# A change to a kernel

A Trainium2 kernel in Tile for eight cores. Each change is traced through the code before it is run; then its result is given, and at the end why.

## The inputs

From the reference program:

~~~python
D_MODEL = 1024
BATCH = 1
SEQ = 1024
DEPTH = 1
SB_HEADS = 8
SB_HEAD_DIM = 128
SB_WIDTH = SB_HEADS * SB_HEAD_DIM
SB_BLOCK = 128
GDN_HEADS = 8
GDN_HEAD_DIM = 128
GDN_WIDTH = GDN_HEADS * GDN_HEAD_DIM
GDN_CONV = 4
GDN_CHUNK = 64
PEER_HEADS = 8
PEER_N_KEYS = 128
PEER_N_EXPERTS = PEER_N_KEYS * PEER_N_KEYS
PEER_D_KEY = 256
PEER_HALF = PEER_D_KEY // 2
PEER_TOPK = 16
PEER_TOKEN_BLOCK = 128
IN_WIDTH = 3 * SB_WIDTH + 3 * GDN_WIDTH + GDN_WIDTH + 2 * GDN_HEADS + 2 * D_MODEL
EPS = 1e-6
kernel_name = "hybrid_stickbreak_gdn_peer_block"
_drawn_inputs = setup_float32
def setup_float32(seed: int = 0) -> dict:
    key = jax.random.key(0)
    ks = jax.random.split(key, 20)
    f32 = jnp.float32
    nrm = lambda k, shape, scale: jax.random.normal(k, shape, f32) * scale
    gain = lambda k, shape: 1.0 + 0.02 * jax.random.normal(k, shape, f32)
    dt = jnp.exp(jax.random.uniform(ks[7], (DEPTH, GDN_HEADS), f32, np.log(1e-3), np.log(1e-1)))
    return {
        "x": jax.random.normal(ks[0], (BATCH, SEQ, D_MODEL), f32),
        "mix_norm_w": gain(ks[1], (DEPTH, D_MODEL)),
        "w_in": nrm(ks[2], (DEPTH, D_MODEL, IN_WIDTH), D_MODEL ** -0.5),
        "sb_q_norm_w": gain(ks[3], (DEPTH, SB_HEAD_DIM)),
        "sb_k_norm_w": gain(ks[4], (DEPTH, SB_HEAD_DIM)),
        "gdn_conv_w": nrm(ks[5], (DEPTH, GDN_CONV, 3 * GDN_WIDTH), GDN_CONV ** -0.5),
        "gdn_a_log": jnp.log(jax.random.uniform(ks[6], (DEPTH, GDN_HEADS), f32, 1.0, 16.0)),
        "gdn_dt_bias": dt + jnp.log(-jnp.expm1(-dt)),
        "gdn_out_norm_w": gain(ks[8], (DEPTH, GDN_HEAD_DIM)),
        "w_branch_sb": nrm(ks[9], (DEPTH, SB_WIDTH, D_MODEL), SB_WIDTH ** -0.5),
        "w_branch_gdn": nrm(ks[10], (DEPTH, GDN_WIDTH, D_MODEL), GDN_WIDTH ** -0.5),
        "w_out": nrm(ks[11], (DEPTH, D_MODEL, D_MODEL), D_MODEL ** -0.5),
        "ffn_norm_w": gain(ks[12], (DEPTH, D_MODEL)),
        "peer_w_q": nrm(ks[13], (DEPTH, D_MODEL, PEER_HEADS * PEER_D_KEY), D_MODEL ** -0.5),
        "peer_keys1": nrm(ks[14], (DEPTH, PEER_HEADS, PEER_N_KEYS, PEER_HALF), PEER_HALF ** -0.5),
        "peer_keys2": nrm(ks[15], (DEPTH, PEER_HEADS, PEER_N_KEYS, PEER_HALF), PEER_HALF ** -0.5),
        "peer_u": nrm(ks[16], (DEPTH, PEER_N_EXPERTS, D_MODEL), D_MODEL ** -0.5),
        "peer_v": nrm(ks[17], (DEPTH, PEER_N_EXPERTS, D_MODEL), PEER_TOPK ** -0.5),
    }
def setup_float32(seed=0):
    import zlib
    import numpy as np
    out = dict(_drawn_inputs(seed))
    spreads = {}
    factors = {'mix_norm_w': 2.896,
     'sb_q_norm_w': 7.777,
     'sb_k_norm_w': 7.49,
     'gdn_out_norm_w': 4.96,
     'ffn_norm_w': 24.874}
    for name, (base, spread) in spreads.items():
        noise = np.random.default_rng([zlib.crc32(name.encode()), seed]).standard_normal(out[name].shape)
        drawn = base * np.exp(spread * noise) if base else spread * noise
        out[name] = __import__('jax').numpy.asarray(drawn.astype(out[name].dtype))
    for name, factor in factors.items():
        out[name] = (out[name] * factor).astype(out[name].dtype)
    return out
def setup_inputs():
    return {k: jnp.asarray(v).astype(jnp.bfloat16) for k, v in setup_float32(0).items()}
~~~

## The kernel

This version passes the check below. Parts that the changes do not touch are left out, as marked.

~~~python
import numpy as np
import ml_dtypes
import concourse.bass as bass
import concourse.tile as tile
from concourse import mybir
from contextlib import ExitStack
F32 = mybir.dt.float32
F32R = mybir.dt.float32r
BF = mybir.dt.bfloat16
I32 = mybir.dt.int32
U32 = mybir.dt.uint32
A = mybir.ActivationFunctionType
ALU = mybir.AluOpType
AX = mybir.AxisListType
ET = mybir.EngineType
S = 1024
D = 1024
P = 128
C = 128
NCH = 8
EPS = 1e-6
GROUPS = [list(range(8))]
HYPER = [(0, 1, 16), (1, 1, 8), (2, 1, 5), (3, 1, 4), (4, 1, 3), (5, 3, 2), (8, 8, 1)]
NCAND = 50
LNEXP = "natural_log_exp_and_others"
def input_shard_spec():
    ax = ("core_a", "core_b", "hbm")
    return {
        "gdn_a_log": (None, ax),
        "gdn_dt_bias": (None, ax),
        "peer_u": (None, ax, None),
        "peer_v": (None, ax, None),
    }
def _consts():
    j = np.arange(P)[:, None]
    i = np.arange(P)[None, :]
    out = [np.eye(P), (j == 0) * np.ones((P, P)), (j == 64) * np.ones((P, P)), (i >= j) * 1.0,
           np.where(j >= i, -1.0, 0.0), -np.ones((P, P)), (i > j) * 1.0, np.ones((P, P))]
    for lev in range(7):
        s = 1 << lev
        m = ((i // (2 * s) == j // (2 * s)) & ((i // s) % 2 == 1) & ((j // s) % 2 == 0)) * 1.0
        out.append(m.T if lev else m)
    return np.stack(out, 1).astype(ml_dtypes.bfloat16)
class Region:
    def __init__(self, mem, lo, hi):
        self.mem, self.at, self.hi, self.rings = mem, lo * 1024, hi * 1024, {}
    def take(self, shape, dt):
        n = int(np.prod(shape[1:])) * (2 if dt == BF else 4)
        o = self.at
        self.at = (o + n + 31) // 32 * 32
        assert self.at <= self.hi, (self.at, self.hi)
        return o
    def tile(self, shape, dt, name, tag=None, ring=1):
        key = tag or name
        if key not in self.rings:
            self.rings[key] = [[self.take(shape, dt) for _ in range(ring)], 0]
        r = self.rings[key]
        o = r[0][r[1] % len(r[0])]
        r[1] += 1
        return self.mem.tile(shape, dt, name=name, tag=f"{name}_{o}", offset=o)
def kernel(tc, ins, outs, dbg=None):
# ... lines 62 to 64 left out
    def dump(name, ap):
        if dbg is not None and name in dbg:
            nc.gpsimd.dma_start(out=dbg[name][tuple(slice(None) for _ in ap.shape)], in_=ap)
    with ExitStack() as top:
        mem = top.enter_context(tc.sbuf_pool(name="mem", bufs=1))
        ps = top.enter_context(tc.psum_pool(name="ps", bufs=8))
        R = lambda lo, hi: Region(mem, lo, hi)
        def bank(dt=F32, n=512):
            return ps.tile([P, n], dt, name="bk", tag="bk")
        def exchange(dst, src, **kw):
            with tc.collective(replica_groups=GROUPS, shared_outs=[dst], sems=1) as cc:
                (sem,) = cc.sems
                inc = cc.remote_dma_broadcast_einops(dst, src, remote_sem=sem, **kw)
                cc.wait_inc(sem, 16, acquire=[dst])
        H = lambda hf: slice(hf * 512, hf * 512 + 512)
        ck = lambda ap: ap.rearrange("p (c t) -> p c t", t=C)
        top.enter_context(tc.manual_schedule(engines={ET.Activation, ET.SP, ET.PE, ET.DVE}))
        region_b = tc.manual_schedule(engines={ET.Pool})
        region_b.__enter__()
        P0, WD, PR = R(0, 14), R(14, 28), R(28, 62)
        XR = R(152, 198)
        WSC = R(126, 152)
        cst = nc.inline_tensor(_consts())
        cb = P0.tile([P, 15, P], BF, "cb")
        nc.sync.dma_start(out=cb[:, 0:1, :], in_=cst[:, 0:1, :])
        smr, smr2 = P0.tile([32, P], BF, "smr"), P0.tile([32, P], BF, "smr2")
        rows = lambda name: ins[name][0, :].rearrange("(k p) -> k p", p=P)
        ab16 = P0.tile([P, 8, 16], BF, "ab16")
        ad_r = P0.tile([P, 2], BF, "ad_r")
        xr = [XR.tile([P, D], BF, f"xr{t}") for t in range(8)]
        raws = {}
        order = [4096, 3072, 5120, 0, 1024, 2048, 6144]
        def load_w(off):
            raw = WSC.tile([P, 8, P], BF, "wraw", ring=3)
            nc.sync.dma_start(out=raw[:], in_=ins["w_in"][0, :, bass.ds(pid * P + off, P)].rearrange("(k p) c -> p k c", p=P))
            return raw
        ld_x = lambda eng, t: eng.dma_start(out=xr[t][:], in_=ins["x"][0, t * P:(t + 1) * P, :])
        ld_x(nc.scalar, 0)
        ld_x(nc.sync, 1)
# ... lines 104 to 114 left out
        for i, nm in enumerate(("gdn_a_log", "gdn_dt_bias")):
            nc.gpsimd.dma_start(out=ad_r[:, i:i + 1], in_=ins[nm][0:1, 0:1].to_broadcast([P, 1]), allow_slow_non_contiguous=True)
        for j in range(3):
            nc.gpsimd.dma_start(out=smr[8 + 4 * j:12 + 4 * j, :], in_=ins["gdn_conv_w"][0, :, bass.ds(pid * P + j * 1024, P)])
        nc.gpsimd.dma_start(out=smr2[0:8, :], in_=rows("ffn_norm_w"))
        for j, nm in enumerate(("sb_q_norm_w", "sb_k_norm_w", "gdn_out_norm_w")):
            nc.gpsimd.dma_start(out=smr2[8 + j:9 + j, :], in_=ins[nm][:, :])
        cf = P0.tile([P, 4, P], F32, "cf")
        selr = P0.tile([P, 2, P], F32R, "selr")
        onesr = P0.tile([P, P], F32R, "onesr")
        nonesr = P0.tile([P, P], F32R, "nonesr")
        idf, idb = cf[:, 0, :], cb[:, 0, :]
        nones, m_strict, onesb = cb[:, 5, :], cb[:, 6, :], cb[:, 7, :]
        lmask = lambda l: cb[:, 8 + l, :]
        eps = P0.tile([P, 1], F32, "eps")
        one = P0.tile([P, 1], F32, "one")
        nc.vector.memset(eps[:], EPS)
        nc.vector.memset(one[:], 1.0)
        nega = P0.tile([P, 1], F32, "nega")
        xoT = P0.tile([P, 8, P], BF, "xoT")
        sgT = WD.tile([P, 16, P], F32, "sgT")
        recvo = WD.tile([P, 8, P], BF, "recvo")
        recvg = WD.tile([P, 8, 2, P], BF, "recvg")
        qn = PR.tile([P, S], F32R, "qn")
        kn = PR.tile([P, S], F32R, "kn")
        vn = PR.tile([P, 8, P], BF, "vn")
        gqk = PR.tile([P, NCH, 2, C], F32R, "gqk")
        gv = PR.tile([P, S], F32R, "gv")
        zr = PR.tile([P, S], F32, "zr")
        gc = PR.tile([P, S], F32, "gc")
        beta = PR.tile([P, S], F32, "beta")
        nc.scalar.preload_act_table_set(LNEXP)
        XT = R(94, 126)
        xT = XT.tile([P, 8, S], F32R, "xT")
        LG = R(62, 94)
        MS = R(198, 206)
        ssq = P0.tile([P, 8], F32, "ssq")
        rs = P0.tile([P, 8], F32, "rs")
        rsb = MS.tile([P, S], F32, "rsb")
        nc.gpsimd.tensor_copy(cf[:, 0, :], idb)
        sm, sm2 = P0.tile([P, 8], F32, "sm"), P0.tile([P, 24], F32, "sm2")
        mw, cw = sm[:], sm2[:, 0:12].rearrange("p (j i) -> p j i", j=3)
        fw, qw, kw_, gow = sm2[:, 12:20], sm2[:, 20:21], sm2[:, 21:22], sm2[:, 22:23]
        ad = P0.tile([P, 2], F32, "ad")
        ab = P0.tile([P, 8, 2], BF, "ab")
        def load_x(t, on_act):
            b = bank(BF, 1024)
            for k in range(8):
                nc.tensor.transpose(b[:, k * P:(k + 1) * P], xr[t][:, k * P:(k + 1) * P], idb)
            (nc.scalar.copy if on_act else nc.vector.tensor_copy)(xT[:, :, t * P:(t + 1) * P], b[:].rearrange("p (k c) -> p k c", k=8))
        def sq_x(t):
            jk = WSC.tile([P, D], BF, "jk")
            nc.scalar.activation(out=jk[:], in_=xr[t][:], func=A.Square, accum_out=ssq[:, t:t + 1])
        def rs_of(hf):
            s4 = slice(hf * 4, hf * 4 + 4)
            nc.scalar.activation(out=rs[:, s4], in_=ssq[:, s4], func=A.Ln, scale=1.0 / D, bias=eps[:])
            nc.scalar.activation(out=rs[:, s4], in_=rs[:, s4], func=A.Exp, scale=-0.5)
        def rsb_of(hf):
            b = bank()
            for i in range(4):
                nc.tensor.matmul(b[:, i * P:(i + 1) * P], lhsT=rs[:, hf * 4 + i:hf * 4 + i + 1].to_broadcast([P, P]), rhs=idf, start=True, stop=True)
            nc.scalar.copy(rsb[:, H(hf)], b[:])
        def project(w, hf):
            b = bank()
            for k in range(8):
                nc.tensor.matmul(b[:], lhsT=w[:, k, :], rhs=xT[:, k, H(hf)], start=(k == 0), stop=(k == 7))
            return b
        def project_part(b, w, hf, ks):
            for k in ks:
                nc.tensor.matmul(b[:], lhsT=w[:, k, :], rhs=xT[:, k, H(hf)], start=(k == 0), stop=(k == 7))
        def conv_diag(j):
            dg = GP.tile([P, 4, P], F32R, "dg", ring=2)
            nc.gpsimd.tensor_tensor(out=dg[:], in0=idf.unsqueeze(1).to_broadcast([P, 4, P]), in1=cw[:, j, :].unsqueeze(2).to_broadcast([P, 4, P]), op=ALU.mult)
            return dg
        def scaled_w(off, pieces=1):
            raw = raws.pop(off)
            w = WSC.tile([P, 8, P], F32R, "wsc", ring=3)
            n = 8 // pieces
            for i in range(pieces):
                kk = slice(i * n, i * n + n)
                nc.gpsimd.tensor_tensor(out=w[:, kk], in0=raw[:, kk], in1=mw[:, kk].unsqueeze(2).to_broadcast([P, n, P]), op=ALU.mult)
            i = order.index(off) + 3
            if i < len(order):
                raws[order[i]] = load_w(order[i])
            return w
        GP = R(184, 198)
        HT = R(24, 28)
        ga = XR.tile([P, S], F32, "ga")
        ge = XR.tile([P, S], F32, "ge")
        G = XR.tile([P, S], F32R, "G")
        hTf = WSC.tile([P, 8, P], F32, "hTf")
        hTh = HT.tile([P, 8, P], BF, "hTh")
        ev = lambda dst, hf, b: nc.vector.tensor_tensor(out=dst, in0=b[:], in1=rsb[:, H(hf)], op=ALU.mult)
        def padded():
            gp = GP.tile([P, S + 4], F32R, "gp", ring=2)
            nc.gpsimd.memset(gp[:, 0:4].bitcast(F32), 0.0)
            return gp
        def ev_pad(gp, hf, b):
            ev(gp[:, 4 + hf * 512:4 + hf * 512 + 512], hf, b)
# ... lines 214 to 228 left out
        wab = WSC.tile([P, 8, P], F32R, "wsc", ring=3)
        for i in range(2):
            nc.gpsimd.tensor_tensor(out=wab[:, :, i * 64:(i + 1) * 64], in0=ab[:, :, i:i + 1].to_broadcast([P, 8, 64]), in1=mw.unsqueeze(2).to_broadcast([P, 8, 64]), op=ALU.mult)
        sq_x(4)
        load_x(6, False)
# ... lines 234 to 262 left out
        def conv(j, gp, dg, sl):
            for hf in range(2):
                b = bank()
                for i in range(4):
                    nc.tensor.matmul(b[:], lhsT=dg[:, i, :], rhs=gp[:, 1 + i + hf * 512:1 + i + hf * 512 + 512], start=(i == 0), stop=(i == 3))
                nc.scalar.activation(out=sl[:, H(hf)], in_=b[:], func=A.Silu)
        sl1, sl0 = LG.tile([P, S], F32, "sl1"), LG.tile([P, S], F32, "sl0")
# ... lines 270 to 282 left out
        rst = MS.tile([P, S], BF, "rst")
        nc.gpsimd.memset(rst[:], 1.0)
        nc.gpsimd.memset(ck(rst[:])[:, :, 0:1], 0.0)
        nc.vector.tensor_copy(cf[:, 1:4], cb[:, 1:4, :])
        nc.vector.tensor_copy(selr[:], cf[:, 1:3, :])
# ... lines 288 to 295 left out
        qraw, kraw = [LG.tile([P, S], F32, "qraw", ring=2) for _ in range(2)]
        vT = MS.tile([P, S], BF, "vT")
        def sb_ev(raw, w):
            for hf in range(2):
                ev(raw[:, H(hf)], hf, project(w, hf))
# ... lines 301 to 307 left out
        PB = R(152, 198)
        cols = PB.tile([P, 4, 8], F32, "cols")
        gb = PB.tile([16, C], F32, "gb")
# ... lines 311 to 315 left out
        def norm_sq(src, on_pool=False):
            sq = LG.tile([P, S], F32R, "sq", ring=2)
            if on_pool:
                nc.gpsimd.tensor_tensor(out=sq[:], in0=src, in1=src, op=ALU.mult)
            else:
                nc.scalar.activation(out=sq[:], in_=src, func=A.Square)
            return sq
        def norm(sq, src, dst, wcol, scale_in, view=lambda a: a):
            bs = [bank(), bank()]
            for hf in range(2):
                nc.tensor.matmul(bs[hf][:], lhsT=onesr[:], rhs=sq[:, H(hf)], start=True, stop=True)
            norm_tail(bs, src, dst, wcol, scale_in, view)
        def norm_r(bs, scale_in):
            r = norm_ln(bs, scale_in)
            nc.scalar.activation(out=r[:], in_=r[:], func=A.Exp, scale=-0.5)
            return r
        def norm_ln(bs, scale_in):
            r = LG.tile([P, S], F32, "rr", ring=2)
            for hf in range(2):
                nc.scalar.activation(out=r[:, H(hf)], in_=bs[hf][:], func=A.Ln, scale=scale_in, bias=eps[:])
            return r
        def norm_tail(bs, src, dst, wcol, scale_in, view=lambda a: a):
            r = norm_r(bs, scale_in)
            nc.vector.scalar_tensor_tensor(out=dst, in0=view(src), scalar=wcol, in1=view(r[:]), op0=ALU.mult, op1=ALU.mult)
        DT = PB.tile([P, 8, C], F32, "DT")
        egr = PB.tile([P, 8, C], F32, "egr")
        qe = PB.tile([P, 8, C], F32R, "qe")
# ... lines 343 to 354 left out
        DTb = PB.tile([P, 8, C], F32, "DTb")
# ... lines 356 to 361 left out
        wz = scaled_w(order[6])
        nc.gpsimd.tensor_tensor(out=DT[:], in0=DT[:], in1=cf[:, 3, :].unsqueeze(1).to_broadcast([P, 8, C]), op=ALU.mult)
        sq_k = norm_sq(kraw[:])
        bv0 = project(w_sbv, 0)
# ... lines 366 to 368 left out
        qws = P0.tile([P, 1], F32, "qws")
        att = PB.tile([P, 8, C], F32R, "att")
        nlt = PB.tile([P, 8, C], BF, "nlt")
        kbe = PB.tile([P, 8, P], F32R, "kbe")
        kwt = PB.tile([P, 8, P], F32R, "kwt")
        vb = PB.tile([P, 8, P], F32R, "vb")
        pair, kq = {}, {}
        def gdn_pair(g):
            b = pair[g] = bank()
            for i in range(4):
                c = g * 4 + i
                nc.tensor.matmul(b[:, i * C:(i + 1) * C], lhsT=gqk[:, c, 0, :], rhs=gqk[:, c, 0, :], start=True, stop=True)
        def gdn_nlt(g):
            cs = slice(g * 4, g * 4 + 4)
            nc.vector.scalar_tensor_tensor(out=nlt[:, cs, :], in0=ck(pair[g][:]), scalar=-1.0, in1=DTb[:, cs, :], op0=ALU.mult, op1=ALU.mult)
        def gdn_att(g):
            cs = slice(g * 4, g * 4 + 4)
            b = bank()
            for i in range(4):
                c = g * 4 + i
                nc.tensor.matmul(b[:, i * C:(i + 1) * C], lhsT=gqk[:, c, 0, :], rhs=gqk[:, c, 1, :], start=True, stop=True)
            nc.vector.tensor_tensor(out=att[:, cs, :], in0=ck(b[:]), in1=DT[:, cs, :], op=ALU.mult)
        nat = []
        def nat_mm(c2):
            if not nat:
                nat.append(bank())
            for i in range(2):
                c = c2 * 2 + i
                nc.tensor.matmul(nat[0][:, i * 256:i * 256 + P], lhsT=gqk[:, c, 0, :], rhs=idr, start=True, stop=True)
                nc.tensor.matmul(nat[0][:, i * 256 + P:(i + 1) * 256], lhsT=gv[:, c * C:(c + 1) * C], rhs=idr, start=True, stop=True)
        kk = lambda i: nat[0][:, i * 256:i * 256 + P]
        def nat_dve(c2):
            for i in range(2):
                c = c2 * 2 + i
                nc.vector.tensor_scalar(out=kbe[:, c, :], in0=kk(i), scalar1=cols[:, 2, c:c + 1], scalar2=None, op0=ALU.mult)
                nc.vector.tensor_scalar(out=vb[:, c, :], in0=nat[0][:, i * 256 + P:(i + 1) * 256], scalar1=cols[:, 1, c:c + 1], scalar2=None, op0=ALU.mult)
        def nat_act(c2):
            for i in range(2):
                c = c2 * 2 + i
                nc.scalar.mul(out=kwt[:, c, :], in_=kk(i), mul=DT[:, c, C - 1:C])
        PBS, MS2 = R(126, 152), R(198, 206)
        osb = PBS.tile([P, S], BF, "osb")
        geo = lambda c, j: (max(512 * c, P * j), 512 * (c + 1) - max(512 * c, P * j))
        sbs, zs_, obs, as_ = {}, {}, {}, {}
        def z_mm(c, j):
            t0, n = geo(c, j)
            z = zs_[c, j] = bank()
            nc.tensor.matmul(z[:, :n], lhsT=kn[:, j * P:(j + 1) * P], rhs=qn[:, t0:t0 + n], start=True, stop=True)
        def z_clip(c, j):
            t0, n = geo(c, j)
            zc = PBS.tile([P, 512], F32R, "zc", ring=4)
            nc.vector.tensor_scalar(out=zc[:, :n], in0=zs_[c, j][:, :n], scalar1=40.0, scalar2=None, op0=ALU.min)
            zs_[c, j] = zc
        def z_logs(c, j):
            t0, n = geo(c, j)
            zc = zs_[c, j]
            e = MS2.tile([P, 512], F32, "sbe", ring=2)
            sp = PBS.tile([P, 512], F32R, "sp", ring=4)
# ... lines 427 to 429 left out
            if t0 == P * j:
                nc.gpsimd.tensor_tensor(out=sp[:, :P], in0=sp[:, :P].bitcast(F32), in1=m_strict, op=ALU.mult)
            sbs[c, j] = (sp, zc[:, :n])
            if j:
                tl = tails[c, j - 1] = PBS.tile([P, 512], F32R, "tl", ring=4)
                if j == 4 * c + 3:
                    nc.gpsimd.tensor_copy(tl[:, :n], sp.bitcast(F32))
                else:
                    nn = geo(c, j + 1)[1]
                    nc.gpsimd.tensor_tensor(out=tl[:, n - nn:n], in0=sp[:, n - nn:n].bitcast(F32), in1=tails[c, j][:, :nn].bitcast(F32), op=ALU.add)
                    if nn < n:
                        nc.gpsimd.tensor_copy(tl[:, :n - nn], sp[:, :n - nn].bitcast(F32))
        tails = {}
        idr, ntri = selr[:, 0, :], selr[:, 1, :]
        nc.vector.tensor_copy(idr, idb)
        nc.vector.tensor_copy(ntri, cb[:, 4, :])
        def p_sum(c, j):
# ... lines 447 to 455 left out
            a = as_[c, j] = MS2.tile([P, 512], BF, "sba", ring=3)
            nc.scalar.activation(out=a[:, :n], in_=pb[:, :n], func=A.Exp)
            if t0 == P * j:
                nc.gpsimd.tensor_tensor(out=a[:, :P], in0=a[:, :P], in1=m_strict, op=ALU.mult)
        def p_out(c, j):
            nj = 4 * c + 4
            if j == nj - 1:
                obs[c] = bank()
            t0, n = geo(c, j)
            nc.tensor.matmul(obs[c][:, t0 - 512 * c:], lhsT=vn[:, j, :], rhs=as_[c, j][:, :n], start=(j == nj - 1), stop=(j == 0), skip_group_check=True)
            if j == 0:
                (nc.scalar.copy if c else nc.vector.tensor_copy)(osb[:, H(c)], obs[c][:])
        elast = PB.tile([P, 8, 1], F32, "elast")
        tps, ttps, Ts, TTs = {}, {}, {}, {}
        flat = lambda t: t[:].rearrange("p c t -> p (c t)")
        def solve_init(g):
            nl0 = PB.tile([P, 4, C], BF, f"nl{g}")
            nc.vector.tensor_tensor(out=nl0[:], in0=nlt[:, g * 4:g * 4 + 4, :], in1=lmask(0).unsqueeze(1).to_broadcast([P, 4, C]), op=ALU.mult)
            TTs[g] = PB.tile([P, 4, C], BF, f"TT{g}", ring=2)
            nc.vector.tensor_tensor(out=TTs[g][:], in0=nl0[:], in1=idb.unsqueeze(1).to_broadcast([P, 4, C]), op=ALU.add)
            tps[g], ttps[g] = bank(), bank()
            for i in range(4):
                nc.tensor.matmul(tps[g][:, i * C:(i + 1) * C], lhsT=TTs[g][:, i, :], rhs=idb, start=(i == 0), stop=True, skip_group_check=True)
            nc.tensor.matmul(ttps[g][:], lhsT=idb, rhs=flat(TTs[g]), start=True, stop=True, skip_group_check=True)
            Ts[g] = PB.tile([P, 4, C], BF, f"T{g}")
            nc.scalar.copy(flat(Ts[g]), tps[g][:])
        WGS = [R(62, 70), R(78, 86), R(70, 78)]
        wgs = []
        def load_gates():
            n = len(wgs)
            if n < 4:
                wg = WGS[n % 3].tile([P, 8, 512], BF, "wg")
                nc.sync.dma_start(out=wg[:], in_=ins["w_in"][0, :, 7184 + n * 512:7184 + (n + 1) * 512].rearrange("(k p) c -> p k c", p=P))
                wgs.append(wg)
        U = R(94, 126)
        uTs = [U.tile([P, 8, 1024], BF, "uT0")]
        UR, UR2, UR3 = R(110, 126), R(38, 46), R(198, 206)
        urs = []
        def u_load(ring):
            j = len(urs)
            if j < 16:
                ur = (UR if j < 8 else UR2 if j < 12 else UR3).tile([P, D], BF, "ur", ring=ring)
                nc.sync.dma_start(out=ur[:], in_=ins["peer_u"][0, j * P:(j + 1) * P, :])
                urs.append(ur)
        u_done = [0]
        def u_steps(m, eng=None):
            for j in range(u_done[0], u_done[0] + m):
                b = bank(BF, 1024)
                for k in range(8):
                    nc.tensor.transpose(b[:, k * P:(k + 1) * P], urs[j][:, k * P:(k + 1) * P], idb)
                dst, src = uTs[j // 8][:, :, (j % 8) * P:(j % 8 + 1) * P], b[:].rearrange("p (k e) -> p k e", k=8)
                if eng == "both":
                    nc.scalar.copy(dst[:, 0:4], src[:, 0:4])
                    nc.vector.tensor_copy(dst[:, 4:8], src[:, 4:8])
                elif eng == "act" or (eng is None and j % 2):
                    nc.scalar.copy(dst, src)
                else:
                    nc.vector.tensor_copy(dst, src)
            u_done[0] += m
        gate_mm = [(n, i, k) for n in range(4) for i in range(4) for k in range(8)]
        gbk = {}
        def gate_sigmoid(n):
            g_ = sgT[:, n * 4:n * 4 + 4, :]
            nc.scalar.activation(out=g_, in_=g_, func=A.Ln, bias=one[:])
            nc.scalar.activation(out=g_, in_=g_, func=A.Exp, scale=-1.0)
        def gates(m):
            for _ in range(min(m, len(gate_mm))):
                n, i, k = gate_mm.pop(0)
                if (i, k) == (0, 0):
                    gbk[n] = bank()
                nc.tensor.matmul(gbk[n][:, i * P:(i + 1) * P], lhsT=wgs[n][:, k, i * P:(i + 1) * P], rhs=hTh[:, k, :], start=(k == 0), stop=(k == 7))
                if (i, k) == (3, 7):
                    load_gates()
                    nc.scalar.activation(out=sgT[:, n * 4:n * 4 + 4, :].rearrange("p a t -> p (a t)"), in_=gbk[n][:], func=A.Exp, scale=-1.0)
# ... lines 530 to 538 left out
        for _ in range(8):
            u_load(8)
        load_gates()
        gdn_nlt(1)
# ... lines 543 to 545 left out
        ev(vT[:, H(0)], 0, bv0)
        nc.gpsimd.tensor_copy(xoT[:], xT[:, :, bass.ds(pid * P, P)].bitcast(F32))
        nc.gpsimd.tensor_tensor(out=hTf[:], in0=xoT[:], in1=rsb[:, bass.ds(pid * P, P)].unsqueeze(1).to_broadcast([P, 8, P]), op=ALU.mult)
        nc.gpsimd.tensor_tensor(out=hTh[:], in0=hTf[:], in1=mw.unsqueeze(2).to_broadcast([P, 8, P]), op=ALU.mult)
        zl = [(c, j) for c in range(2) for j in reversed(range(4 * c + 4))]
        sums, outs_ = list(zl), list(zl)
        def do_sum():
            if sums:
                p_sum(*sums.pop(0))
        apb = []
        for l in range(1, 7):
            if l == 6:
                TTf = PB.tile([P, 8, C], F32R, "TTf", tag="DTb")
                nkc = PB.tile([P, 8, C], F32R, "nkc", tag="egr")
            Aa = {}
            for g in range(2):
# ... lines 562 to 565 left out
                Aa[g] = PB.tile([P, 4, C], BF, f"Aa{g}")
# ... lines 567 to 571 left out
            else:
                gates(8)
            if l > 2:
                nat_mm(l - 3)
            for g in range(2):
                if l < 6:
                    for i in range(4):
                        nc.tensor.matmul(tps[g][:, i * C:(i + 1) * C], lhsT=TTs[g][:, i, :], rhs=Aa[g][:, i, :], start=False, stop=True, skip_group_check=True)
                    Ts[g] = PB.tile([P, 4, C], BF, f"T{g}")
# ... lines 581 to 583 left out
            if 2 < l < 6:
                gates(8)
            if l > 2:
                nat_dve(l - 3)
                nat_act(l - 3)
            if l < 6:
                for g in range(2):
                    TTs[g] = PB.tile([P, 4, C], BF, f"TT{g}", ring=2)
                    nc.scalar.copy(flat(TTs[g]), ttps[g][:])
            if l == 1:
# ... lines 594 to 597 left out
                nc.scalar.activation(out=cols[:, 3, :], in_=cols[:, 0, :], func=A.Exp)
                nc.gpsimd.tensor_tensor(out=qn[:], in0=qraw[:], in1=r_q[:], op=ALU.mult)
                bz = bank()
                project_part(bz, wz, 1, range(0, 4))
# ... lines 602 to 615 left out
            if l == 3:
                nc.scalar.activation(out=r_k[:], in_=r_k[:], func=A.Exp, scale=-0.5)
            if l == 4:
                nc.vector.scalar_tensor_tensor(out=kn[:], in0=kraw[:], scalar=qws[:], in1=r_k[:], op0=ALU.mult, op1=ALU.mult)
                nc.scalar.activation(out=egr[:], in_=ck(gc[:]), func=A.Exp)
                nc.gpsimd.tensor_tensor(out=qe[:], in0=gqk[:, :, 1, :].bitcast(F32), in1=egr[:], op=ALU.mult)
                nc.gpsimd.tensor_copy(elast[:], egr[:, :, C - 1:C])
            if l > 4:
                zz = zl[2 * l - 10:2 * l - 8]
                for k in zz:
                    z_mm(*k)
                if l == 6:
                    for g in range(2):
                        nc.vector.tensor_copy(TTf[:, g * 4:g * 4 + 4, :].rearrange("p c t -> p (c t)"), ttps[g][:])
                for k in zz:
                    z_clip(*k)
                if l == 6:
                    gates(8)
                    for g in range(2):
                        b = bank()
                        for i in range(4):
                            c = g * 4 + i
                            nc.tensor.matmul(b[:, i * C:(i + 1) * C], lhsT=kbe[:, c, :], rhs=TTf[:, c, :], start=True, stop=True)
                        nc.scalar.mul(out=nkc[:, g * 4:g * 4 + 4, :].rearrange("p c t -> p (c t)"), in_=b[:], mul=-1.0)
                for k in zz:
                    z_logs(*k)
        WBR = R(62, 94)
        wb = []
        def load_branches():
            for nm in ("w_branch_sb", "w_branch_gdn"):
                wb.append(WBR.tile([P, 8, D], BF, nm))
                wload(nc.sync, wb[-1][:], nm)
        wload = lambda eng, dst, name: eng.dma_start(out=dst, in_=ins[name][0].rearrange("(k p) c -> p k c", p=P))
        zs1 = [k for k in zl if k[0]]
        def do_z():
            if zs1:
                k = zs1.pop(0)
                z_mm(*k)
                z_clip(*k)
                z_logs(*k)
        for _ in range(4):
            u_load(4)
        WOA, WOR = R(188, 196), R(126, 146)
        wo_ = [WOA.tile([P, 4, D], BF, "woa")]
        w_o = ins["w_out"][0].rearrange("(k p) c -> p k c", p=P)
        nc.sync.dma_start(out=wo_[0][:], in_=w_o[:, 0:4])
        do_sum()
        do_sum()
        do_z()
        do_z()
        oT = PB.tile([P, S], F32, "oT", tag="DT")
        sq = PR.tile([P, S], F32R, "sqo", tag="gc")
        r = PR.tile([P, S], F32, "ro", tag="beta")
        og = PB.tile([P, 2, S], BF, "og", tag="kbe")
        su = PR.tile([P, S], F32, "su", tag="gv")
        def z_silu(hf):
            nc.vector.tensor_scalar(out=su[:, H(hf)], in0=zr[:, H(hf)], scalar1=-1.0, scalar2=40.0, op0=ALU.mult, op1=ALU.min)
            nc.scalar.activation(out=su[:, H(hf)], in_=su[:, H(hf)], func=A.Exp)
            nc.scalar.activation(out=su[:, H(hf)], in_=su[:, H(hf)], func=A.Ln, bias=one[:])
        def gdn_var(h):
            n = h.stop - h.start
            b = bank()
            nc.tensor.matmul(b[:, :n], lhsT=onesr[:], rhs=sq[:, h], start=True, stop=True)
            nc.scalar.activation(out=r[:, h], in_=b[:, :n], func=A.Ln, scale=1.0 / P, bias=eps[:])
        def gdn_scale(h):
            nc.vector.scalar_tensor_tensor(out=r[:, h], in0=r[:, h], scalar=-0.5, in1=su[:, h], op0=ALU.mult, op1=ALU.subtract)
        def gdn_exp(h):
            nc.scalar.activation(out=r[:, h], in_=r[:, h], func=A.Exp)
        def gdn_prod(eng, h):
            eng.tensor_tensor(out=r[:, h], in0=r[:, h], in1=zr[:, h], op=ALU.mult)
            eng.tensor_tensor(out=oT[:, h], in0=oT[:, h], in1=r[:, h], op=ALU.mult)
        def gdn_split(eng, h):
            nc.scalar.copy(og[:, 0, h], oT[:, h])
            eng.tensor_tensor(out=og[:, 1, h], in0=oT[:, h], in1=og[:, 0, h], op=ALU.subtract)
        st = None
        s1, s2, s3 = slice(0, 512), slice(512, 768), slice(768, 1024)
        steps = {"S": do_sum, "Z": do_z, "O": lambda: p_out(*outs_.pop(0)), "U": lambda: u_steps(1, "dve"), "V": lambda: u_steps(1, "act"), "G": lambda: gates(8)}
        plan = [("G", "GU"), ("S", "GZOV"), ("S", "GZOSZ"), ("OS", "GZOU"), ("S", "ZOV"), ("S", "ZOSU"), ("OS", "VOS"), ("OS", "O")]
        for c in range(8):
            vbk = bank()
            nc.tensor.matmul(vbk[:, :P], lhsT=TTf[:, c, :], rhs=vb[:, c, :], start=True, stop=(c == 0))
            if c:
                nc.tensor.matmul(vbk[:, :P], lhsT=nkc[:, c, :], rhs=st[:], start=False, stop=True)
            if c == 7:
                gdn_var(s2)
            vnew = PB.tile([P, P], F32R, "vnew", ring=2)
            nc.vector.tensor_copy(vnew[:], vbk[:, :P])
            if c == 7:
                gdn_scale(s1)
                gdn_scale(s2)
            for k in plan[c][0]:
                steps[k]()
            ob = bank()
            if c:
                nc.tensor.matmul(ob[:, :C], lhsT=st[:], rhs=qe[:, c, :], start=True, stop=False)
            if c < 7:
                sb_ = bank()
                nc.tensor.matmul(sb_[:, :P], lhsT=kwt[:, c, :], rhs=vnew[:], start=True, stop=True)
                st2 = MS2.tile([P, P], F32R, "st2", ring=2)
                if c:
                    nc.vector.scalar_tensor_tensor(out=st2[:], in0=st[:].bitcast(F32), scalar=elast[:, c, :], in1=sb_[:, :P], op0=ALU.mult, op1=ALU.add)
                else:
                    nc.vector.tensor_copy(st2[:], sb_[:, :P])
                st = st2
            nc.tensor.matmul(ob[:, :C], lhsT=vnew[:], rhs=att[:, c, :], start=(c == 0), stop=True)
            nc.scalar.copy(oT[:, c * C:(c + 1) * C], ob[:, :C])
            if c == 6:
                nc.scalar.activation(out=sq[:, s2], in_=oT[:, s2], func=A.Square)
            if c == 7:
                nc.scalar.activation(out=sq[:, s3], in_=oT[:, s3], func=A.Square)
            for k in plan[c][1]:
                steps[k]()
            if c == 3:
                gates(128)
                load_branches()
            if c in (0, 1):
                z_silu(c)
            if c in (2, 3):
                nc.vector.tensor_scalar(out=zr[:, H(c - 2)], in0=zr[:, H(c - 2)], scalar1=gow, scalar2=None, op0=ALU.mult)
            if c == 4:
                nc.scalar.activation(out=sq[:, s1], in_=oT[:, s1], func=A.Square)
            if 3 < c:
                g_ = sgT[:, (c - 4) * 4:(c - 3) * 4, :]
                nc.vector.tensor_scalar(out=g_, in0=g_, scalar1=1e18, scalar2=None, op0=ALU.min)
            if c == 5:
                gdn_var(s1)
        gdn_exp(s1)
        gdn_prod(nc.gpsimd, s1)
        gdn_var(s3)
        gdn_scale(s3)
        while outs_:
            steps["O"]()
        assert not sums and not outs_
        gdn_exp(s2)
        gdn_prod(nc.vector, s2)
        gdn_exp(s3)
        gdn_prod(nc.vector, s3)
        gdn_split(nc.vector, s2)
        gdn_split(nc.vector, s3)
        gdn_split(nc.gpsimd, s1)
        for n in range(4):
            gate_sigmoid(n)
        u_steps(8 - u_done[0], "both")
        uTs.append(U.tile([P, 8, 1024], BF, "uT1"))
        region_b.__exit__(None, None, None)
        exchange(recvo[:], osb[:], rearrange="R p (S t) -> S p R t")
        exchange(recvg[:], og[:], rearrange="R p a (S t) -> S p R a t")
        for _ in range(4):
            u_load(4)
        wo_.append(WOR.tile([P, 4, D], BF, "wob"))
        gate_dma = WOR.tile([1, 16], BF, "gate_dma")
        nc.sync.dma_start(out=gate_dma[:], in_=recvg[0:1, 0, 0, 0:16])
        nc.sync.dma_start(out=wo_[1][:], in_=w_o[:, 4:8])
        keysT = WOR.tile([P, 8, 2, P], BF, "keysT")
        KR = R(146, 150)
        krs = []
        for nm in ("peer_keys1", "peer_keys2"):
            kr = KR.tile([P, 8, P], BF, "kr", ring=2)
            nc.sync.dma_start(out=kr[:], in_=ins[nm][0].rearrange("h n d -> n h d"))
            krs.append(kr)
        WQ = R(152, 184)
        wqs = [WQ.tile([P, 8, 512], BF, f"wq{q4}") for q4 in range(4)]
        for q4 in range(2):
            nc.sync.dma_start(out=wqs[q4][:], in_=ins["peer_w_q"][0][:, q4 * 512:(q4 + 1) * 512].rearrange("(k p) c -> p k c", p=P))
        HA = R(28, 44)
        hall = HA.tile([P, 2, 8, 8, 64], BF, "hall")
        PD1, PD2 = R(46, 62), R(184, 198)
        mT = PD1.tile([P, 8, P], F32, "mT")
        mh = PD1.tile([P, 8, P], BF, "mh")
        ml = PD1.tile([P, 8, P], BF, "ml")
        x2T = R(22, 26).tile([P, 8, P], F32, "x2T")
        u_steps(2)
        for src, w, parts in ((0, wb[0], 1), (1, wb[1], 2)):
            if src:
                u_steps(3)
                for q4 in range(2, 4):
                    nc.sync.dma_start(out=wqs[q4][:], in_=ins["peer_w_q"][0][:, q4 * 512:(q4 + 1) * 512].rearrange("(k p) c -> p k c", p=P))
            for g in range(2):
                b = bank()
                for i in range(4):
                    n = g * 4 + i
                    for k in range(8):
                        for a in range(parts):
                            rhs = recvo[:, k, :] if src == 0 else recvg[:, k, a, :]
                            nc.tensor.matmul(b[:, i * P:(i + 1) * P], lhsT=w[:, k, n * P:(n + 1) * P], rhs=rhs, start=(k == 0 and a == 0), stop=(k == 7 and a == parts - 1))
                ks = slice(g * 4, g * 4 + 4)
                bv = b[:].rearrange("p (k t) -> p k t", k=4)
                if src == 0:
                    nc.vector.tensor_tensor(out=mT[:, ks, :], in0=bv, in1=sgT[:, ks, :], op=ALU.mult)
                else:
                    t_ = PD1.tile([P, 4, P], F32, "mt", tag=f"mt{g}")
                    nc.vector.tensor_tensor(out=t_[:], in0=bv, in1=sgT[:, 8 + g * 4:12 + g * 4, :], op=ALU.mult)
                    nc.vector.tensor_tensor(out=mT[:, ks, :], in0=mT[:, ks, :], in1=t_[:], op=ALU.add)
                    nc.scalar.copy(mh[:, ks, :], mT[:, ks, :])
                    nc.vector.tensor_tensor(out=ml[:, ks, :], in0=mT[:, ks, :], in1=mh[:, ks, :], op=ALU.subtract)
        dump("mT", mT[:])
        u_steps(1)
        sq2 = PD2.tile([P, 8, P], BF, "sq2")
        for g in range(2):
            b = bank()
            for i in range(4):
                n = g * 4 + i
                for k in range(8):
                    nc.tensor.matmul(b[:, i * P:(i + 1) * P], lhsT=wo_[k // 4][:, k % 4, n * P:(n + 1) * P], rhs=mh[:, k, :], start=(k == 0), stop=False)
                    nc.tensor.matmul(b[:, i * P:(i + 1) * P], lhsT=wo_[k // 4][:, k % 4, n * P:(n + 1) * P], rhs=ml[:, k, :], start=False, stop=(k == 7))
            ks = slice(g * 4, g * 4 + 4)
            nc.vector.tensor_tensor(out=x2T[:, ks, :], in0=b[:].rearrange("p (k t) -> p k t", k=4), in1=xoT[:, ks, :], op=ALU.add)
            nc.scalar.activation(out=sq2[:, ks, :], in_=x2T[:, ks, :], func=A.Square)
        dump("x2T", x2T[:])
        b = bank()
        for k in range(8):
            nc.tensor.matmul(b[:, :P], lhsT=onesb, rhs=sq2[:, k, :], start=(k == 0), stop=(k == 7))
        rs2 = PD2.tile([P, P], F32, "rs2")
        nc.scalar.activation(out=rs2[:], in_=b[:, :P], func=A.Ln, scale=1.0 / D, bias=eps[:])
        nc.scalar.activation(out=rs2[:], in_=rs2[:], func=A.Exp, scale=-0.5)
        x2w = PD1.tile([P, 8, P], F32, "x2w", tag="mT")
        hh = PD1.tile([P, 2, 8, 64], BF, "hh")
        nc.vector.tensor_tensor(out=x2w[:], in0=x2T[:], in1=fw.unsqueeze(2).to_broadcast([P, 8, P]), op=ALU.mult)
        for sd in range(2):
            b3 = bank(BF, 1024)
            for h in range(8):
                nc.tensor.transpose(b3[:, h * P:(h + 1) * P], krs[sd][:, h, :], idb)
            nc.scalar.copy(keysT[:, :, sd, :], b3[:].rearrange("p (h n) -> p h n", h=8))
        u_steps(1, "act")
        tk = lambda ap, f: ap[:, :, f * 64:(f + 1) * 64]
        rsf = lambda f: rs2[:, f * 64:(f + 1) * 64].unsqueeze(1).to_broadcast([P, 8, 64])
        for f in range(2):
            nc.vector.tensor_tensor(out=hh[:, f], in0=tk(x2w, f), in1=rsf(f), op=ALU.mult)
            exchange(hall[:, f], hh[:, f], repeat="R p k t -> S p R k t")
        SC = R(14, 22).tile([P, 16, P], F32, "SC")
        qq = []
        def score(g):
            b2 = bank()
            for i in range(4):
                row = g * 4 + i
                for a in range(2):
                    nc.tensor.matmul(b2[:, i * P:(i + 1) * P], lhsT=qq[g][a][:, i * P:(i + 1) * P], rhs=keysT[:, row // 2, row % 2, :], start=(a == 0), stop=(a == 1))
            nc.scalar.copy(SC[:, g * 4:g * 4 + 4, :].rearrange("p a n -> p (a n)"), b2[:])
        for g in range(4):
            b = bank()
            for i in range(4):
                for k in range(8):
                    nc.tensor.matmul(b[:, i * P:(i + 1) * P], lhsT=wqs[g][:, k, i * P:(i + 1) * P], rhs=hh[:, :, k, :], start=(k == 0), stop=(k == 7))
            qh = PD2.tile([P, 512], BF, "qh", ring=2)
            ql = PD2.tile([P, 512], BF, "ql", ring=2)
            nc.scalar.copy(qh[:], b[:])
            nc.vector.tensor_tensor(out=ql[:], in0=b[:], in1=qh[:], op=ALU.subtract)
            qq.append((qh, ql))
            if g:
                score(g - 1)
        u_steps(1, "act")
        score(3)
        dump("SC", SC[:])
        GAR = R(62, 94)
        GA = GAR.tile([P, 16, 2, 8, 64], BF, "GA")
        def act_tile(f, j):
            b = bank()
            for k in range(8):
                nc.tensor.matmul(b[:], lhsT=uTs[j // 8][:, k, (j % 8) * P:(j % 8 + 1) * P], rhs=hall[:, f, :, k, :], start=(k == 0), stop=(k == 7))
            nc.scalar.activation(out=GA[:, j, f].rearrange("p r t -> p (r t)"), in_=b[:], func=A.Gelu)
        acts = [(f, j) for f in range(2) for j in range(16)]
        NA1, NA2 = 14, 24
        for f, j in acts[:NA1]:
            act_tile(f, j)
        TK = R(126, 142)
        v16 = TK.tile([P, 16, 16], F32, "v16")
        i16 = TK.tile([P, 16, 16], U32, "i16")
        for row in range(16):
            s2 = TK.tile([P, P], F32, "s2", ring=2)
            nc.vector.max(out=v16[:, row, 0:8], in_=SC[:, row, :])
            nc.vector.max_index(out=i16[:, row, 0:8], in_max=v16[:, row, 0:8], in_values=SC[:, row, :])
            nc.vector.match_replace(out=s2[:], in_to_replace=v16[:, row, 0:8], in_values=SC[:, row, :], imm_value=-3e38)
            nc.vector.max(out=v16[:, row, 8:16], in_=s2[:])
            nc.vector.max_index(out=i16[:, row, 8:16], in_max=v16[:, row, 8:16], in_values=s2[:])
        idx = TK.tile([P, 8, 2, 16], F32, "idx")
        nc.vector.tensor_copy(idx[:].rearrange("p h s i -> p (h s) i"), i16[:])
        nc.vector.tensor_scalar(out=idx[:, :, 0, :], in0=idx[:, :, 0, :], scalar1=128.0, scalar2=None, op0=ALU.mult)
        vv = v16[:].rearrange("p (h s) i -> p h s i", s=2)
        cand = TK.tile([P, 8, NCAND], F32, "cand")
        pay = TK.tile([P, 8, NCAND], F32, "pay")
        o = 0
        for (i0, ni, nj) in HYPER:
            for eng, src, dst in ((nc.vector, vv, cand), (nc.gpsimd, idx[:], pay)):
                d = dst[:, :, o:o + ni * nj].rearrange("p h (i j) -> p h i j", i=ni)
                eng.tensor_tensor(out=d, in0=src[:, :, 0, i0:i0 + ni].unsqueeze(3).to_broadcast([P, 8, ni, nj]),
                                  in1=src[:, :, 1, 0:nj].unsqueeze(2).to_broadcast([P, 8, ni, nj]), op=ALU.add)
            o += ni * nj
        topv = TK.tile([P, 8, 16], F32, "topv")
        for h in range(8):
            c2 = TK.tile([P, NCAND], F32, "c2", ring=2)
            nc.vector.max(out=topv[:, h, 0:8], in_=cand[:, h, :])
            nc.vector.match_replace(out=c2[:], in_to_replace=topv[:, h, 0:8], in_values=cand[:, h, :], imm_value=-3e38)
            nc.vector.max(out=topv[:, h, 8:16], in_=c2[:])
        bc = lambda ap: ap.to_broadcast([P, 8, NCAND])
        sel = TK.tile([P, 8, NCAND], F32, "sel")
        nc.vector.tensor_tensor(out=sel[:], in0=cand[:], in1=bc(topv[:, :, 15:16]), op=ALU.is_ge)
        gt = TK.tile([P, 8, NCAND], F32, "gt")
        nc.vector.tensor_tensor(out=gt[:], in0=cand[:], in1=bc(topv[:, :, 0:1]), op=ALU.subtract)
        nc.scalar.activation(out=gt[:], in_=gt[:], func=A.Exp)
        nc.vector.tensor_tensor(out=gt[:], in0=gt[:], in1=sel[:], op=ALU.mult)
        zs = TK.tile([P, 8], F32, "zs")
        nc.vector.reduce_sum(out=zs[:], in_=gt[:], axis=AX.X)
        nc.vector.reciprocal(zs[:], zs[:])
        nc.vector.tensor_tensor(out=gt[:], in0=gt[:], in1=bc(zs[:].unsqueeze(2)), op=ALU.mult)
        gi = TK.tile([P, 8, NCAND], I32, "gi")
        nc.vector.tensor_scalar(out=gi[:], in0=gt[:], scalar1=float(2 ** 20 - 1), scalar2=None, op0=ALU.mult)
        g1 = TK.tile([P, 8, NCAND], I32, "g1")
        g0 = TK.tile([P, 8, NCAND], I32, "g0")
        nc.vector.tensor_scalar(out=g1[:], in0=gi[:], scalar1=10, scalar2=None, op0=ALU.logical_shift_right)
        nc.vector.tensor_scalar(out=g0[:], in0=gi[:], scalar1=1023, scalar2=None, op0=ALU.bitwise_and)
        SG = R(14, 22)
        ex = SG.tile([P, 2, 8, 16], F32, "ex")
        for f, g_ in ((0, g1), (1, g0)):
            key = TK.tile([P, 8, NCAND], F32, "key", tag=("gt", "gi")[f])
            nc.vector.scalar_tensor_tensor(out=key[:], in0=pay[:], scalar=1024.0, in1=g_[:], op0=ALU.mult, op1=ALU.add)
            nc.vector.scalar_tensor_tensor(out=key[:], in0=key[:], scalar=1.0, in1=sel[:], op0=ALU.add, op1=ALU.mult)
            for h in range(8):
                c2 = TK.tile([P, NCAND], F32, "c2", ring=2)
                nc.vector.max(out=ex[:, f, h, 0:8], in_=key[:, h, :])
                nc.vector.match_replace(out=c2[:], in_to_replace=ex[:, f, h, 0:8], in_values=key[:, h, :], imm_value=-1.0)
                nc.vector.max(out=ex[:, f, h, 8:16], in_=c2[:])
        exi = SG.tile([P, 2, P], I32, "exi")
        nc.vector.tensor_scalar(out=exi[:], in0=ex[:].rearrange("p f h k -> p f (h k)"), scalar1=-1.0, scalar2=None, op0=ALU.add)
        ti = SG.tile([P, 4, P], I32, "ti")
        nc.vector.tensor_scalar(out=ti[:, 0, :], in0=exi[:, 0, :], scalar1=17, scalar2=None, op0=ALU.logical_shift_right)
        nc.vector.tensor_scalar(out=ti[:, 1, :], in0=exi[:, 0, :], scalar1=10, scalar2=127, op0=ALU.logical_shift_right, op1=ALU.bitwise_and)
        nc.vector.tensor_scalar(out=ti[:, 2:4, :], in0=exi[:], scalar1=1023, scalar2=None, op0=ALU.bitwise_and)
        tf = SG.tile([P, 3, P], F32, "tf")
# ... lines 944 to 949 left out
        eT = SG.tile([P, 3, P], BF, "eT")
# ... lines 951 to 956 left out
        for j in range(16):
            vj = (V1 if j < 9 else V2).tile([P, D], BF, f"v{j}")
            nc.sync.dma_start(out=vj[:], in_=ins["peer_v"][0, j * P:(j + 1) * P, :])
            vt.append(vj)
        IO = R(146, 150)
        iot = IO.tile([P, P, 16], BF, "iot")
        nc.gpsimd.iota(iot[:], pattern=[[1, P], [0, 16]], base=0, channel_multiplier=0, allow_small_or_imprecise_dtypes=True)
        OHR = R(126, 142)
        WSR = R(198, 206)
        WRR = R(152, 184)
        wr = [WRR.tile([P, 8, 16, 32], BF, f"wr{q}") for q in range(4)]
        FR, PRR, FO = R(94, 104), R(36, 46), R(28, 36)
        FIN = (R(110, 126), R(126, 142))
        rest = list(acts[NA2:])
        def onehots(u):
            tq = slice(u * 16, u * 16 + 16)
            oh = [OHR.tile([P, P, 16], BF, f"oh{e}", ring=2) for e in range(2)]
            for e in range(2):
                nc.vector.tensor_tensor(out=oh[e][:], in0=iot[:], in1=eT[:, e, tq].unsqueeze(1).to_broadcast([P, P, 16]), op=ALU.is_equal)
            nc.vector.tensor_tensor(out=oh[0][:], in0=oh[0][:], in1=eT[:, 2, tq].unsqueeze(1).to_broadcast([P, P, 16]), op=ALU.mult)
            return oh
        def scatter(u, oh, ws):
            for t4 in range(4):
                b = bank()
                for i in range(4):
                    t = t4 * 4 + i
                    nc.tensor.matmul(b[:, i * P:(i + 1) * P], lhsT=oh[1][:, :, t], rhs=oh[0][:, :, t], start=True, stop=True)
                o = (u % 2) * 16 + t4 * 4
                nc.scalar.copy(ws[:, :, o:o + 4], b[:].rearrange("p (t e) -> p e t", t=4))
        def weigh(q):
            f, t0 = q // 2, (q % 2) * 32
            for j in range(16):
                g_ = GA[:, j, f, :, t0:t0 + 32]
                nc.vector.tensor_tensor(out=g_, in0=g_, in1=wr[q][:, :, j, :], op=ALU.mult)
        def scatter_half(u, ws, fill):
            oh = onehots(u)
            fill()
            scatter(u, oh, ws)
            if u % 2:
                q = u // 2
                exchange(wr[q][:], ws[:], rearrange="R p (S j) t -> S p R j t")
        def partial(part, d2, q, k0):
            f, t0 = q // 2, (q % 2) * 32
            b = bank()
            for dd in range(2):
                d = d2 * 2 + dd
                for j in range(16):
                    nc.tensor.matmul(b[:, dd * 256:(dd + 1) * 256], lhsT=vt[j][:, d * P:(d + 1) * P], rhs=GA[:, j, f, :, t0:t0 + 32], start=(j == 0), stop=(j == 15))
            nc.scalar.copy(part[:, d2 * 2 - k0:d2 * 2 + 2 - k0, :].rearrange("p a t -> p (a t)"), b[:])
        def send(part, nk):
            prec = PRR.tile([P, 8, nk, 32], BF, "prec", ring=2)
            exchange(prec[:], part[:], rearrange="R p k (S t) -> S p R k t")
            return prec
        def finish(prec, q, k0, nk):
# ... lines 1011 to 1014 left out
            fo = FO.tile([P, nk, 32], BF, "fo", ring=2)
# ... lines 1016 to 1019 left out
            ft = FO.tile([32, nk * P], BF, "ft", ring=2)
# ... lines 1021 to 1023 left out
            fin = FIN[(q + k0 // 4) % 2].tile([32, 8, nk * P], BF, "fin")
            exchange(fin[:], ft[:], repeat="R p d -> S p R d")
            nc.sync.dma_start(out=out[0].rearrange("(r q i) d -> q i r d", q=4, i=32)[q][:, :, k0 * P:(k0 + nk) * P], in_=fin[:])
        def some_acts():
            for _ in range(2):
                act_tile(*rest.pop(0))
        for q in range(2):
            ws = WSR.tile([P, P, 32], BF, "ws")
# ... lines 1032 to 1036 left out
        for q in range(3):
            part = FR.tile([P, 8, 256], BF, "part", ring=2)
            if q < 2:
                ws = WSR.tile([P, P, 32], BF, "ws")
            for i in range(4):
                if q < 2 and i < 2:
                    scatter_half(4 + 2 * q + i, ws, lambda: partial(part, i, q, 0))
                else:
                    partial(part, i, q, 0)
# ... lines 1046 to 1049 left out
        half = [FR.tile([P, 4, 256], BF, "part", ring=2) for _ in range(2)]
# ... lines 1051 to 1059 left out
~~~

## The check

Each version is built for the chip and then run in the instruction-level simulator with its race detector on. The run must end, and the outputs must be finite and agree with the reference within bounds. A version can fail by a data race, a semaphore race, a deadlock, NaN or inf, wrong values, a read of memory that it has not written, or a refusal by the build. The simulator fills memory that was never written with NaN and refuses most reads of bytes that still belong to an earlier tile. Tile gives a tile its slot at its first write; tiles of one tag take their slots in the order in which the code first writes them, while other ready work may be reordered; a deadlock over slots is found when the kernel is built.

## Change 1, to the kernel above

~~~diff
--- before.py
+++ after.py
@@ -689,8 +689,8 @@
             eng.tensor_tensor(out=og[:, 1, h], in0=oT[:, h], in1=og[:, 0, h], op=ALU.subtract)
         st = None
         s1, s2, s3 = slice(0, 512), slice(512, 768), slice(768, 1024)
-        steps = {"S": do_sum, "Z": do_z, "O": lambda: p_out(*outs_.pop(0)), "U": lambda: u_steps(1, "dve"), "V": lambda: u_steps(1, "act"), "G": lambda: gates(8)}
-        plan = [("G", "GU"), ("S", "GZOV"), ("S", "GZOSZ"), ("OS", "GZOU"), ("S", "ZOV"), ("S", "ZOSU"), ("OS", "VOS"), ("OS", "O")]
+        steps = {"S": do_sum, "Z": do_z, "O": lambda: p_out(*outs_.pop(0)), "U": lambda: u_steps(1, "dve"), "G": lambda: gates(8)}
+        plan = [("G", "GU"), ("S", "GZOU"), ("S", "GZOSZ"), ("OS", "GZOU"), ("S", "ZOU"), ("S", "ZOSU"), ("OS", "UOS"), ("OS", "O")]
         for c in range(8):
             vbk = bank()
             nc.tensor.matmul(vbk[:, :P], lhsT=TTf[:, c, :], rhs=vb[:, c, :], start=True, stop=(c == 0))
@@ -745,6 +745,7 @@
         gdn_scale(s3)
         while outs_:
             steps["O"]()
+        steps["U"]()
         assert not sums and not outs_
         gdn_exp(s2)
         gdn_prod(nc.vector, s2)
@@ -752,20 +753,22 @@
         gdn_prod(nc.vector, s3)
         gdn_split(nc.vector, s2)
         gdn_split(nc.vector, s3)
-        gdn_split(nc.gpsimd, s1)
+        gdn_split(nc.vector, s1)
         for n in range(4):
             gate_sigmoid(n)
-        u_steps(8 - u_done[0], "both")
+        u_steps(8 - u_done[0], "dve")
         uTs.append(U.tile([P, 8, 1024], BF, "uT1"))
         region_b.__exit__(None, None, None)
         exchange(recvo[:], osb[:], rearrange="R p (S t) -> S p R t")
         exchange(recvg[:], og[:], rearrange="R p a (S t) -> S p R a t")
-        for _ in range(4):
-            u_load(4)
         wo_.append(WOR.tile([P, 4, D], BF, "wob"))
         gate_dma = WOR.tile([1, 16], BF, "gate_dma")
         nc.sync.dma_start(out=gate_dma[:], in_=recvg[0:1, 0, 0, 0:16])
+        for _ in range(2):
+            u_load(4)
         nc.sync.dma_start(out=wo_[1][:], in_=w_o[:, 4:8])
+        for _ in range(2):
+            u_load(4)
         keysT = WOR.tile([P, 8, 2, P], BF, "keysT")
         KR = R(146, 150)
         krs = []
@@ -784,10 +787,9 @@
         mh = PD1.tile([P, 8, P], BF, "mh")
         ml = PD1.tile([P, 8, P], BF, "ml")
         x2T = R(22, 26).tile([P, 8, P], F32, "x2T")
-        u_steps(2)
+        u_steps(4, "dve")
         for src, w, parts in ((0, wb[0], 1), (1, wb[1], 2)):
             if src:
-                u_steps(3)
                 for q4 in range(2, 4):
                     nc.sync.dma_start(out=wqs[q4][:], in_=ins["peer_w_q"][0][:, q4 * 512:(q4 + 1) * 512].rearrange("(k p) c -> p k c", p=P))
             for g in range(2):
@@ -809,7 +811,7 @@
                     nc.scalar.copy(mh[:, ks, :], mT[:, ks, :])
                     nc.vector.tensor_tensor(out=ml[:, ks, :], in0=mT[:, ks, :], in1=mh[:, ks, :], op=ALU.subtract)
         dump("mT", mT[:])
-        u_steps(1)
+        u_steps(2, "act")
         sq2 = PD2.tile([P, 8, P], BF, "sq2")
         for g in range(2):
             b = bank()
@@ -863,7 +865,6 @@
             qq.append((qh, ql))
             if g:
                 score(g - 1)
-        u_steps(1, "act")
         score(3)
         dump("SC", SC[:])
         GAR = R(62, 94)
~~~

### Trace

1. The hunks, in order.
   - `steps` loses "V", and the plan becomes "GU", "GZOU", "GZOSZ", "GZOU", "ZOU", "ZOSU", "UOS", "O". This touches the evacuation engine of `u_steps` banks (tag "bk") and writes to `uTs[0]`.
   - One `steps["U"]()` is added after the drain of `outs_`.
   - `gdn_split(nc.gpsimd, s1)` moves to `nc.vector`; it touches `og[:, 1, 0:512]`.
   - `u_steps(8 - u_done[0], "both")` becomes "dve".
   - The four `u_load(4)` calls move after `gate_dma`, two before and two after the `wo_[1]` load. They touch UR3, 198 to 206 KiB, and SP order.
   - `u_steps(2)` becomes `u_steps(4, "dve")`; the `u_steps(3)` under `if src:` is deleted.
   - `u_steps(1)` before `sq2` becomes `u_steps(2, "act")`.
   - `u_steps(1, "act")` before `score(3)` is deleted.

2. Does the new plan call a key that no longer exists? The letters used are G, U, S, Z, O, all in `steps`. No "V" remains in the printed plan. Closed by the new `steps` dictionary.

3. Index of the first eight transposes. In the loop U occurs at c=0, 1, 3, 4, 5, 6: six calls, j=0..5. The added call does j=6. Then `u_steps(8 - u_done[0], "dve")` is `u_steps(1)`, j=7. All write `uTs[0]` columns 0..1023. The old count was six (U, V, U, V, U, V) and then two. Lines 530 to 538 and 602 to 615 are left out; the `8 - u_done[0]` form still lands on eight if they hold at most one more step. The first half therefore ends with `u_done[0] == 8`.

4. PSUM for the added U. `bank(BF, 1024)` is 2048 bytes per partition, one bank. It is written by eight transposes and emptied by `nc.vector.tensor_copy`. The added step stands after `gdn_scale(s3)`, whose input comes from the earlier `gdn_var(s3)`, and nothing that the earlier instructions need comes from the U copy. The transposes have unit step and even runs, so the PSUM page's pairing rule is met. A PSUM source with a bf16 SBUF destination is legal on VectorE. No cycle appears.

5. The Vector split of s1. `gdn_split` does `nc.scalar.copy(og[:, 0, h], oT[:, h])`, then `tensor_tensor(out=og[:, 1, h], in0=oT[:, h], in1=og[:, 0, h])`. `oT[:, s1]` is last written by `gdn_prod(nc.gpsimd, s1)`, on another engine; Tile puts semaphores on that dependence and on the scalar copy. Both inputs are SBUF tiles of all 128 partitions, so both start in quadrant 0 and the Vector quadrant hazard of the Trainium skill's VectorE page does not apply. The Pool product precedes without depending on any later Vector work. Closed; only contention for the shared port changes.

6. The moved loads. Two loops of two give four loads, so `len(urs)` goes 12 to 16 as before, and `urs[12..15]` take the four 2 KiB slots of UR3. `gate_dma` reads `recvg`, which the exchange of `og` fills; SP then issues u12, u13, the second half of `w_out`, u14, u15. The exchange needs `og` and nothing from those loads, so SP's later position makes no loop. The old holders of 198 to 206 (`sbe`, `sba`, `st2`) end with the attention work, before the exchanges. Does a transpose precede its load in the program? The first `u_steps(4, "dve")` takes j=8..11, loaded by the earlier four `u_load(4)` calls into UR2; j=12 and later follow the moved loads. Closed.

7. Reuse of UR2. `hall` at 28 to 44 overlays part of 38 to 46. Its first write is `exchange(hall[:, f], ...)`, after `hh`. Transposes j=8..11 now all stand at the start of the branch section, before it. Tile owns the release and `acquire=[dst]` covers the remote write. No new hazard.

8. Count of the second eight transposes, by hand.
   - Old: `u_steps(2)` j=8, 9; `u_steps(3)` j=10, 11, 12; `u_steps(1)` j=13; `u_steps(1, "act")` after the `keysT` loop j=14; `u_steps(1, "act")` before `score(3)` j=15. Total 8, `u_done` 16.
   - New: `u_steps(4, "dve")` j=8..11; `u_steps(2, "act")` j=12, 13; the untouched `u_steps(1, "act")` after `keysT` j=14; the last is deleted. Total 7, `u_done` 15.

   Is the missing step made up by the added `steps["U"]`? No: that one only shortened the remainder call from two to one, and the first half still ends at eight. It could not run into j=8, because `uTs` has one entry until `uTs.append(...)`, after it.

9. What is left unwritten. j=15 would have written `uTs[1][:, :, 896:1024]`. Its source `urs[15]` is loaded, but no transpose reads it. `uT1` is the second tile of `U = R(94, 126)`: `uT0` takes 8*1024*2 = 16384 bytes, so `uT1` begins at 110 KiB. UR also begins at 110 KiB, with eight 2048-byte slots for `urs[0..7]`. Column block k of `uT1` begins at 110 KiB + 2048*k, and the unwritten part is bytes 1792..2047 of each block: the last 256 bytes of each old `urs[k]` row. Those bytes were written by earlier tiles and never by `uT1`.

10. Is that part read? `act_tile(f, j)` uses `lhsT=uTs[j // 8][:, k, (j % 8) * P:(j % 8 + 1) * P]`; for j=15 this is `uTs[1][:, k, 896:1024]`, exactly the gap. `acts` holds (0,15) at index 15 and (1,15) at index 31. The first loop, `acts[:NA1]`, runs indices 0..13, j=0..13, all written. `rest = list(acts[NA2:])` holds indices 24..31, ending with (1,15), popped by `some_acts`. The consumers of indices 14 to 23, and the calls of `some_acts`, are in left-out lines. `weigh` and `partial` use `GA[:, j, f, ...]` for j up to 15, and GA's first printed writer is `act_tile`, so the read at j=15 is part of the printed dataflow.

11. Could an unseen line fill it? The diff adds no `u_steps` beyond those counted, and the old printed calls already totalled 16, with `urs` limited by `if j < 16`. An extra hidden step in the second half would have indexed `urs[16]` in the passing version. So the gap stands.

12. Weighing. The engine swaps, the Vector split, the load order and the buffer reuse all close. The transpose count does not: seven steps replace eight, and block 15 of the expert matrix is never put into `uT1`. On every schedule the PE reads bytes there that still hold the old `urs` tiles, which the simulator refuses before any wrong activation could reach the output comparison. The forecast is a read of memory never written under that tile, at `act_tile(0, 15)`.

Verdict before the run: it reads memory that it has not written, or goes out of bounds (chance of passing: 3 in 100).

### Result

The version read memory that it had not written, or went out of bounds.

~~~text
concourse.bass_interp.WorkerFailure: Worker process crashed during simulation: 1 (exit code 1), 2 (exit code 1), 3 (exit code 1), 4 (exit code 1), 5 (exit code 1), 6 (exit code 1), 7 (exit code 1), 8 (exit code 1)
Worker 1 raised RuntimeError: Attempt to read data for sbuf tensor uT1_1616 (id: 246) accessed memory that's potentially conflicting with
- ur_652 (line 60, id: 113)
(The other workers' errors are in this exception's `raised`, and on stderr.)
~~~

## Trying a fix

Steps 8 to 10 hold: the message's `uT1_1616` is read where block `j=15` was never written, and the conflicting `ur_652` fits an old row in `UR`. The repair must supply the eighth transpose; before `score(3)`, `urs[15]` is loaded and `act_tile` has not begun.

~~~diff
--- before.py
+++ after.py
@@ -866,4 +866,5 @@
             if g:
                 score(g - 1)
+        u_steps(1, "act")
         score(3)
         dump("SC", SC[:])
~~~

The second half becomes 4 + 2 + 1 + 1 = 8 steps, so `u_done` ends at 16 and all of `uT1` is written before its readers. The added step takes one bank at a place where the passing version took it. What remains is a second fault that the crash hid, in the moved loads or the Vector evacuations; their order and buffers show no cycle, so the risk is small. Chance of passing: 93 in 100.

The patched version passed the check.

The run confirms that the eighth transpose removes the refusal and that no second fault hid behind it in the simulator; the patched version was not run on a chip. The patch cures the fault and gives up one deletion of the change. By the code, `u_steps(3, "act")` before `sq2` would also supply `j=15`. The moved loads and engine swaps passed only together, so none is proven alone.

## Why change 1 failed

The rule that decides the case is the check's own: the simulator refuses most reads of bytes that still belong to an earlier tile until the new tile writes them, and the matmul's read of `uT1` here is one of those. Before the change, the call deleted before `score(3)` wrote the last block of `uT1`. A chip would be harmed (not run): by the code, the matmul would take untransposed rows of old `urs` tiles as experts of that block and give wrong activations.

The trace in hindsight. Step 8 decided it and holds, and so does step 9, which placed the gap over the old `ur` slots.

Step 12's choice of `act_tile(0, 15)` as the first reader rests on left-out lines, since the calls for `acts` indices 14 to 23 are not printed. Step 3 hedges on left-out lines too, and `8 - u_done[0]` absorbs that. In step 7, `acquire=[dst]` makes this core's later reads and writes of `hall` wait for the count; it does not hold the peers' writes back until this core's transposes have read `UR2`. The patched version settles the doubt whether an unseen call filled block 15, and shows that the engine swaps, the Vector split and the moved loads together pass the simulator.

To carry over. When a change redistributes calls of a counter-driven helper such as `u_steps`, sum the arguments before and after, and match the total to every block the consumer reads; here one deleted call left the last block of `uT1` unwritten.
